# A change to a kernel

A Trainium2 kernel in Tile. Each change is traced through the code before it is run; then its result is given, and at the end why.

## The inputs

From the reference program:

~~~python
D_MODEL = 1024
BATCH = 1
SEQ = 512
DEPTH = 1
HEAD_DIM = 64
N_HEADS = D_MODEL // HEAD_DIM
DIL_HEADS = N_HEADS // 2
SB_HEADS = N_HEADS - DIL_HEADS
DIL_WIDTH = DIL_HEADS * HEAD_DIM
SB_WIDTH = SB_HEADS * HEAD_DIM
QKV_WIDTH = 3 * DIL_WIDTH + 3 * SB_WIDTH
DILATED_BRANCHES = ((128, 1), (512, 4), (2048, 16))
ROPE_DIM = HEAD_DIM // 4
ROPE_THETA = 500000.0
Q_BLOCK = 128
PEER_HEADS = 8
N_SUBKEYS = 128
N_EXPERTS = N_SUBKEYS * N_SUBKEYS
PEER_KEY_DIM = 256
PEER_TOPK = 16
TOKEN_BLOCK = 128
LN_EPS = 1e-5
DEEPNORM_ALPHA = (2.0 * DEPTH) ** 0.25
DEEPNORM_BETA = (8.0 * DEPTH) ** -0.25
kernel_name = "hybrid_dilated_stickbreak_peer_deepnorm"
_drawn_inputs = setup_inputs
def setup_inputs(seed: int = 0) -> dict:
    key = jax.random.key(seed)
    ks = jax.random.split(key, 12)
    f32 = jnp.float32
    x = jax.random.normal(ks[0], (BATCH, SEQ, D_MODEL), f32)
    col_scale = jnp.concatenate([
        jnp.ones((2 * DIL_WIDTH,), f32), jnp.full((DIL_WIDTH,), DEEPNORM_BETA, f32),
        jnp.ones((2 * SB_WIDTH,), f32), jnp.full((SB_WIDTH,), DEEPNORM_BETA, f32)])
    w_in = jax.random.normal(ks[1], (DEPTH, D_MODEL, QKV_WIDTH), f32) * (D_MODEL ** -0.5) * col_scale
    w_out = jax.random.normal(ks[2], (DEPTH, D_MODEL, D_MODEL), f32) * (D_MODEL ** -0.5) * DEEPNORM_BETA
    ln1_g = 1.0 + 0.02 * jax.random.normal(ks[3], (DEPTH, D_MODEL), f32)
    ln1_b = 0.02 * jax.random.normal(ks[4], (DEPTH, D_MODEL), f32)
    peer_wq = jax.random.normal(ks[5], (DEPTH, D_MODEL, PEER_HEADS * PEER_KEY_DIM), f32) * (D_MODEL ** -0.5)
    peer_sub_keys = jax.random.normal(ks[6], (DEPTH, PEER_HEADS, 2, N_SUBKEYS, PEER_KEY_DIM // 2), f32) \
        * ((PEER_KEY_DIM // 2) ** -0.5)
    peer_u = jax.random.normal(ks[7], (DEPTH, N_EXPERTS, D_MODEL), f32) * (D_MODEL ** -0.5)
    peer_v = jax.random.normal(ks[8], (DEPTH, N_EXPERTS, D_MODEL), f32) * DEEPNORM_BETA * (PEER_HEADS ** -0.5)
    ln2_g = 1.0 + 0.02 * jax.random.normal(ks[9], (DEPTH, D_MODEL), f32)
    ln2_b = 0.02 * jax.random.normal(ks[10], (DEPTH, D_MODEL), f32)
    return {"x": x, "w_in": w_in, "w_out": w_out, "ln1_g": ln1_g, "ln1_b": ln1_b,
            "peer_wq": peer_wq, "peer_sub_keys": peer_sub_keys, "peer_u": peer_u,
            "peer_v": peer_v, "ln2_g": ln2_g, "ln2_b": ln2_b}
def setup_inputs(seed=0):
    import zlib
    import numpy as np
    out = dict(_drawn_inputs(seed))
    spreads = {}
    factors = {}
    for name, (base, spread) in spreads.items():
        noise = np.random.default_rng([zlib.crc32(name.encode()), seed]).standard_normal(out[name].shape)
        drawn = base * np.exp(spread * noise) if base else spread * noise
        out[name] = __import__('jax').numpy.asarray(drawn.astype(out[name].dtype))
    for name, factor in factors.items():
        out[name] = (out[name] * factor).astype(out[name].dtype)
    return out
~~~

## The kernel

This version passes the check below.

~~~python
from contextlib import ExitStack
from itertools import cycle
import numpy as np
import concourse.bass as bass
import concourse.tile as tile
from concourse import mybir
from concourse._compat import with_exitstack
F32 = mybir.dt.float32
F32R = mybir.dt.float32r
BF16 = mybir.dt.bfloat16
I32 = mybir.dt.int32
U32 = mybir.dt.uint32
AF = mybir.ActivationFunctionType
OP = mybir.AluOpType
AX = mybir.AxisListType
PSUM = bass.MemoryType.PSUM
P = 128
S = 512
D = 1024
KD = D // P
NT = S // P
HD = 64
NH = 8
PH = 8
TOPK = 16
NSEL = PH * TOPK
ALPHA = float(np.float32(2.0 ** 0.25))
EPS = 1e-5
NEG = -1.0e30
FMIN = -3.0e38
CUTS = [16, 8, 5, 4, 3, 2, 2, 2] + [1] * 8
OFFS = [sum(CUTS[:i]) for i in range(16)]
NCAND = sum(CUTS)
def make_consts():
    half = 8
    inv_freq = (np.float32(500000.0) ** (-np.arange(half, dtype=np.float32) * np.float32(2.0) / np.float32(16))).astype(np.float32)
    ang = np.arange(S, dtype=np.float32)[:, None] * inv_freq[None, :]
    c, s_ = np.cos(ang), np.sin(ang)
    cs = np.concatenate([c, c, -s_, s_], axis=1).astype(np.float32)
    cs = np.ascontiguousarray(cs.reshape(NT, P, 32).transpose(1, 0, 2))
    t = np.arange(P)[:, None]
    s = np.arange(P)[None, :]
    blocks = []
    for delta in range(NT - 1, -1, -1):
        d = delta * P + t - s
        mult = ((d >= 0) & (d <= 128)).astype(np.float64) + ((d >= 0) & (d % 4 == 0)) + ((d >= 0) & (d % 16 == 0))
        with np.errstate(divide="ignore"):
            blocks.append(np.where(mult > 0, -np.log(mult), -NEG))
    mask_a = np.concatenate(blocks, axis=1).astype(np.float32)
    mask_b = np.where(t < s, 0.0, NEG).astype(np.float32)
    tri = np.where(t >= s, -1.0, 0.0).astype(np.float32)
    offs = np.array(OFFS, np.float32)
    doff = np.diff(np.array([0] + OFFS, np.float32))
    iota = np.arange(16, dtype=np.float32)
    small = np.concatenate([offs, doff, iota, np.arange(P, dtype=np.float32)])
    small = np.ascontiguousarray(np.broadcast_to(small[None, :], (P, 48 + P)).astype(np.float32))
    return {"c_cs": cs, "c_maska": mask_a, "c_maskb": mask_b, "c_tri": tri, "c_small": small,
            "c_ident": np.eye(P, dtype=np.float32)}
PARTS = (0,), (1, 2, 3)
SPAN = slice(0, P), slice(P, S)
ND = S - 2 * P
GRP = 16
NG32 = ND // GRP
CG = 8
TG = 4
LEAD = 36
KT = 6
MIXB = (5, 4, 2)
PRE0 = 64
QGATH = 3
QH = 2
PRE1 = 7
GSTEP = 24
GBUF = 3
GB1, GB2 = 5, 4
NG = 4 * P
GEND = P - 8
WBUF = 4
GST = 64
MAGIC = 12582912.0
PRE = 2 * P - 8
@with_exitstack
def build(ctx, nc, tc, a):
    def open_pool(stack, name, side, bufs=1, space=None):
        kw = {"space": space} if space is not None else {}
        return stack.enter_context(tc.tile_pool(name=name, bufs=bufs, side=side, **kw))
    const = open_pool(ctx, "const", "left")
    keep = open_pool(ctx, "keep", "left")
    ps_h = open_pool(ctx, "ps_h", "left", 2, PSUM)
    front = ctx.enter_context(ExitStack())
    ps_f = open_pool(front, "ps_f", "right", 1, PSUM)
    gat = open_pool(ctx, "gat", "right")
    rqs = ExitStack()
    rp = open_pool(rqs, "rp", "right")
    xsp = open_pool(rqs, "xsp", "right")
    wsp = open_pool(rqs, "wsp", "right")
    rq = open_pool(rqs, "rq", "right")
    wst = open_pool(ctx, "wst", "left", 2)
    qs = ExitStack()
    qkv = open_pool(qs, "qkv", "left")
    work = open_pool(qs, "work", "left", 2)
    qws = ExitStack()
    qw = open_pool(qws, "qw", "left")
    def high(pool, src, shape, nm, bufs=2):
        hi = pool.tile(shape, F32R, name=nm + "h", bufs=bufs)
        lo = pool.tile(shape, F32R, name=nm + "l", bufs=bufs)
        nc.scalar.activation(hi, src, AF.Copy)
        return hi, lo
    def low(src, parts):
        nc.vector.tensor_sub(parts[1], src, parts[0].bitcast(F32))
    def mm3(ps, ah, al, bh, bl, first, last, **kw):
        nc.tensor.matmul(ps, ah, bh, start=first, stop=False, **kw)
        nc.tensor.matmul(ps, ah, bl, start=False, stop=False, **kw)
        nc.tensor.matmul(ps, al, bh, start=False, stop=last, **kw)
    def wload(src, shape):
        w = wst.tile(shape, F32, name="w", bufs=WBUF)
        nc.sync.dma_start(w, src)
        parts = high(wsp, w, shape, "w")
        low(w, parts)
        return parts
    mm_banks = cycle(("m0", "m1", "m2"))
    def bank(nm):
        if nm == "mm":
            nm = next(mm_banks)
        return (ps_h if nm == "h" else ps_f).tile([P, 512], F32, name=nm, bufs=2 if nm == "h" else 1)
    def half_stats(r, st, i):
        nc.vector.bn_stats(st[:, i], r[:, i * 512:(i + 1) * 512])
    def stats_tile():
        return keep.tile([P, 2, 6], F32, name="st", bufs=4)
    def stats(st):
        s_ = stats_steps(st)
        next(s_)
        return next(s_)
    def stats_steps(st):
        mv = keep.tile([P, 2], F32, name="mv", bufs=2)
        nc.vector.bn_aggr(mv, st.rearrange("p a b -> p (a b)"))
        w = keep.tile([P, 4], F32, name="lw", bufs=2)
        nc.vector.tensor_scalar_add(w[:, 0:1], mv[:, 1:2], EPS)
        nc.scalar.activation(w[:, 1:2], w[:, 0:1], AF.Ln)
        nc.scalar.activation(w[:, 2:3], w[:, 1:2], AF.Exp, scale=-0.5)
        yield mv
        nc.vector.tensor_mul(w[:, 3:4], w[:, 2:3], w[:, 2:3])
        nc.vector.tensor_mul(w[:, 3:4], w[:, 3:4], w[:, 0:1])
        nc.vector.tensor_scalar(w[:, 3:4], w[:, 3:4], -0.5, 1.5, op0=OP.mult, op1=OP.add)
        nc.vector.tensor_mul(w[:, 2:3], w[:, 2:3], w[:, 3:4])
        yield mv, w[:, 2:3]
    def transpose4(src, nm="tr"):
        tr = bank(nm).rearrange("p (j t) -> p j t", j=4)
        for j in range(4):
            nc.tensor.transpose(tr[:, j], src[:, j * P:(j + 1) * P], ident)
        return tr
    nc.scalar.preload_act_table_set("natural_log_exp_and_others")
    ones = const.tile([P, 1], F32, name="ones")
    nc.vector.memset(ones, 1.0)
    x2 = keep.tile([P, NT, D], F32, name="x2")
    gate0 = keep.tile([P, NSEL], F32, name="gate0")
    eidx = [[keep.tile([P, NSEL // 2], I32, name=f"eidx{t}{e}") for e in range(2)] for t in range(2)]
    hg = keep.tile([P, NSEL], F32, name="hg")
    gate1 = keep.tile([P, NSEL], F32, name="gate1")
    hg1 = keep.tile([P, NSEL], F32, name="hg1")
    gd = tc.dram_tile([P, P // CG - 1, NG32 - 1, CG, GRP], F32, name="gd")
    xh = xsp.tile([P, KD, S - P], F32R, name="x2h")
    xl = xsp.tile([P, KD, S - P], F32R, name="x2l")
    x0f = xsp.tile([P, KD, P], F32, name="x0f")
    o0f = xsp.tile([P, KD, P], F32, name="o0f")
    kA = qkv.tile([P, 4, S], F32, name="kA")
    kB = qkv.tile([P, 4, S], F32, name="kB")
    qA, qB = {}, {}
    v = qkv.tile([P, NT, D], F32, name="v")
    ident = const.tile([P, P], F32, name="c_ident")
    cs = qw.tile([P, NT, 32], F32, name="c_cs")
    small = const.tile([P, 48 + P], F32, name="c_small")
    iota = small[:, 48:]
    smallb = const.tile([P, 48], BF16, name="smallb")
    def xs(tb, k):
        sl = slice((tb - 1) * P, tb * P)
        return xh[:, k, sl], xl[:, k, sl]
    def split_x(k, t):
        nc.scalar.activation(xh[:, k], t, AF.Copy)
        nc.vector.tensor_sub(xl[:, k], t, xh[:, k].bitcast(F32))
    def rotary(q, tb):
        c_ = cs[:, tb, None, :]
        t1 = qw.tile([P, NH, 16], F32, name="t1")
        t2 = qw.tile([P, NH, 16], F32, name="t2")
        nc.vector.tensor_mul(t1, q[:, :, 0:16], c_[:, :, 0:16].to_broadcast([P, NH, 16]))
        nc.vector.tensor_mul(t2[:, :, 0:8], q[:, :, 8:16], c_[:, :, 16:24].to_broadcast([P, NH, 8]))
        nc.vector.tensor_mul(t2[:, :, 8:16], q[:, :, 0:8], c_[:, :, 24:32].to_broadcast([P, NH, 8]))
        nc.vector.tensor_add(q[:, :, 0:16], t1, t2)
    def turn(q, dst):
        tr = bank("tr").rearrange("p (j t) -> p j t", j=4)
        for j in range(4):
            nc.tensor.transpose(tr[:, j], q[:, 2 * j:2 * j + 2].rearrange("p h d -> p (h d)"), ident)
        nc.scalar.activation(dst, tr, AF.Copy)
    GROUPS = ("rot", kA, 1.0), ("tok", 0, 1.0), ("rot", qA, -0.125), ("t", kB, 1.0), ("tok", 512, 1.0), ("t", qB, 0.125)
    def target(g, pair):
        dst = GROUPS[g][1]
        if isinstance(dst, dict):
            dst[pair] = qkv.tile([P, 4, len(PARTS[pair]) * P], F32, name=f"q{'AB'[dst is qB]}{pair}")
            return dst[pair]
        return dst if isinstance(dst, int) else dst[:, :, SPAN[pair]]
    def place_tok(tb, kind, dst, scale, ps):
        if kind == "tok":
            nc.scalar.activation(v[:, tb, dst:dst + 512], ps, AF.Copy)
            return
        q = qw.tile([P, NH, HD], F32, name="q", bufs=2)
        nc.scalar.activation(q.rearrange("p h d -> p (h d)"), ps, AF.Copy, scale=scale)
        if kind == "rot":
            rotary(q, tb)
        turn(q, dst)
    def project_block0():
        for g, (kind, _, scale) in enumerate(GROUPS):
            dst = target(g, 0)
            ps = bank("mm")
            wd, kn = (256, 4) if kind == "t" else (512, 2)
            for i in range(4):
                ch, kq = (i // 2, i % 2) if kind == "t" else (0, i)
                w = wst.tile([P, kn, wd], F32, name="w", bufs=WBUF)
                src = a["w_in"][g, i].rearrange("p (k c) -> p k c", k=kn)
                if g == i == 0:
                    for k in range(2):
                        (nc.scalar, nc.sync)[k].dma_start(w[:, k], src[:, k])
                        (nc.sync, nc.scalar)[k].dma_start(x0f[:, 2 * k:2 * k + 2], a["xT"][:, 2 * k:2 * k + 2, :P])
                    nc.scalar.dma_start(x0f[:, 4:], a["xT"][:, 4:, :P])
                else:
                    nc.sync.dma_start(w, src)
                for k in range(kn):
                    kk = kn * kq + k
                    nc.tensor.matmul(ps[:, ch * wd:(ch + 1) * wd], x0f[:, kk], w[:, k], start=kk == 0, stop=kk == KD - 1)
                yield
            if g == 0:
                for t, n_ in ((ident, "c_ident"), (cs, "c_cs"), (small, "c_small")):
                    nc.gpsimd.dma_start(t, a[n_])
            place_tok(0, kind, dst, scale, ps)
    def project_in():
        tbs = PARTS[1]
        n = len(tbs)
        for g, (kind, _, scale) in enumerate(GROUPS):
            dst = target(g, 1)
            pst = None if kind == "t" else [bank("mm") for _ in range(n)]
            wd, kn = (256, 4) if kind == "t" else (512, 2)
            for i in range(4):
                ch, kq = (i // 2, i % 2) if kind == "t" else (0, i)
                if g == 0:
                    for k in range(2):
                        t = qw.tile([P, 3 * P], F32, name="xt", bufs=2)
                        nc.sync.dma_start(t, a["xT"][:, 2 * kq + k, P:])
                        split_x(2 * kq + k, t)
                wh, wl = wload(a["w_in"][g, i].rearrange("p (k c) -> p k c", k=kn), [P, kn, wd])
                if kind == "t" and kq == 0:
                    pst = [bank("mm") for _ in range(2)]
                for k in range(kn):
                    kk = kn * kq + k
                    if kind == "t":
                        for j in range(2):
                            sl = slice(j * P, (j + 1) * P)
                            mm3(pst[j][:, :n * P], wh[:, k, sl], wl[:, k, sl], xh[:, kk], xl[:, kk], kk == 0, kk == KD - 1)
                    else:
                        for t in range(n):
                            mm3(pst[t], *xs(tbs[t], kk), wh[:, k], wl[:, k], kk == 0, kk == KD - 1)
                    if k < kn - 1:
                        yield
                if kind == "t" and kq == 1:
                    for j in range(2):
                        nc.scalar.activation(dst[:, 2 * ch + j], pst[j][:, :n * P], AF.Copy, scale=scale)
                yield
            if kind != "t":
                for t in range(n):
                    place_tok(tbs[t], kind, dst if kind == "tok" else dst[:, :, t * P:(t + 1) * P], scale, pst[t])
    def group(tb):
        st = {"po": bank("h")}
        for n_ in ("nm", "z", "rz"):
            st[n_] = work.tile([P, NH], F32, name=n_, bufs=3)
        return st
    def head_a(tb, h, st, tag):
        n = (tb + 1) * P
        rows = slice((h % 2) * 64, (h % 2) * 64 + 64)
        ps = bank(tag)
        nc.tensor.matmul(ps[:, :n], qA[tb > 0][rows, h // 2, max(tb - 1, 0) * P:max(tb, 1) * P], kA[rows, h // 2, :n], start=True, stop=True)
        yield
        s_ = work.tile([P, 512], F32, name="su", bufs=5)
        nc.vector.tensor_tensor_reduce(s_[:, :n], ps[:, :n], maska[:, (3 - tb) * P:], 1.0, 3.0e38,
                                       op0=OP.add, op1=OP.min, accum_out=st["nm"][:, h:h + 1])
        yield
        nc.scalar.activation(s_[:, :n], s_[:, :n], AF.Exp, bias=st["nm"][:, h:h + 1], scale=-1.0, accum_out=st["z"][:, h:h + 1])
        yield
        tr = ps.rearrange("p (b t) -> p b t", b=4)
        for kb in range(tb + 1):
            nc.tensor.transpose(tr[:, kb], s_[:, kb * P:(kb + 1) * P], ident)
        yield
        pT = s_.rearrange("p (b t) -> p b t", b=4)
        if tb == 3:
            nc.vector.tensor_copy(pT, tr)
        else:
            nc.scalar.activation(pT[:, :tb + 1], tr[:, :tb + 1], AF.Copy)
        yield
        for kb in range(tb + 1):
            nc.tensor.matmul(st["po"][:, h * HD:(h + 1) * HD], pT[:, kb], v[:, kb, h * HD:(h + 1) * HD], start=kb == 0, stop=kb == tb)
        yield
    def head_b(tb, h, st, tag):
        n = (tb + 1) * P
        rows = slice((h % 2) * 64, (h % 2) * 64 + 64)
        ps = bank(tag).rearrange("p (b t) -> p b t", b=4)
        for kb in range(tb + 1):
            nc.tensor.matmul(ps[:, kb], kB[rows, h // 2, kb * P:(kb + 1) * P], qB[tb > 0][rows, h // 2, max(tb - 1, 0) * P:max(tb, 1) * P],
                             start=kb == 0, stop=False, skip_group_check=True)
        nc.tensor.matmul(ps[:, tb], identb, maskb, start=False, stop=True, skip_group_check=True)
        yield
        zf = ps.rearrange("p b t -> p (b t)")[:, :n]
        u = work.tile([P, 512], F32, name="su", bufs=5)
        nc.scalar.activation(u[:, :n], zf, AF.Abs)
        nc.scalar.activation(u[:, :n], u[:, :n], AF.Exp, scale=-1.0)
        nc.scalar.activation(u[:, :n], u[:, :n], AF.Ln, bias=ones)
        yield
        nc.vector.scalar_tensor_tensor(u[:, :n], zf, 0.0, u[:, :n], op0=OP.max, op1=OP.add)
        yield
        nc.tensor.matmul(zf, tri, u[:, :n], start=False, stop=tb == 0, skip_group_check=True)
        for j in range(1, tb + 1):
            nc.tensor.matmul(zf[:, :n - j * P], mones, u[:, j * P:n], start=False, stop=j == tb, skip_group_check=True)
        yield
        nc.scalar.activation(u[:, :n], zf, AF.Exp)
        yield
        at = u.rearrange("p (b t) -> p b t", b=4)
        for kb in range(tb + 1):
            nc.tensor.matmul(st["po"][:, h * HD:(h + 1) * HD], at[:, kb], v[:, kb, 512 + h * HD:512 + (h + 1) * HD], start=kb == 0, stop=kb == tb)
        yield
    def close_a(st):
        o = work.tile([P, 512], F32, name="o", bufs=3)
        nc.vector.reciprocal(st["rz"], st["z"])
        nc.vector.tensor_mul(o.rearrange("p (h d) -> p h d", h=NH), st["po"].rearrange("p (h d) -> p h d", h=NH), st["rz"][:, :, None].to_broadcast([P, NH, HD]))
        return o
    def close_b(st):
        o = work.tile([P, 512], F32, name="o", bufs=3)
        nc.scalar.activation(o, st["po"], AF.Copy)
        return o
    def heads(tb, done, one, close, k0):
        st = group(tb)
        for h in range(NH):
            for _ in one(tb, h, st, next(tags)):
                pass
            yield
        done.append((close(st), tb, k0))
    def heads_a(tb, done):
        return heads(tb, done, head_a, close_a, 0)
    def heads_b(tb, done):
        return heads(tb, done, head_b, close_b, 4)
    def xcol(tb, ks):
        return x1[:, ks] if tb == 1 else xf[:, ks, (tb - 2) * P:(tb - 1) * P]
    def place(done):
        for o, tb, k0 in done:
            tr = transpose4(o)
            if tb:
                nc.scalar.activation(xcol(tb, slice(k0, k0 + 4)), tr, AF.Copy)
                continue
            nc.scalar.activation(o0f[:, k0:k0 + 4], tr, AF.Copy)
        done.clear()
    def epilogue(kind, tb, st):
        o = (close_a if kind == "a" else close_b)(st)
        yield
        place([(o, tb, 0 if kind == "a" else 4)])
        yield
    def attend_a(tb):
        done = []
        yield from heads_a(tb, done)
        place(done)
    def attend_b(tb):
        done = []
        yield from heads_b(tb, done)
        place(done)
    def x0(ks):
        return x0f[:, ks]
    def until(main, side, ratio):
        n = 0
        for _ in main:
            n += 1
            while n >= ratio:
                n -= ratio
                next(side, None)
    def chain(*steps):
        for s_ in steps:
            yield from s_
    def run(*steps):
        ratio = steps[-1] if isinstance(steps[-1], tuple) else (1,) * len(steps)
        for _ in mix(*steps[:len(ratio)], ratio):
            pass
    def mix(*steps):
        ratio = steps[-1]
        live = [(s_, r) for s_, r in zip(steps, ratio)]
        while live:
            for s_, r in list(live):
                for _ in range(r):
                    if next(s_, s_) is s_:
                        live.remove((s_, r))
                        break
                    yield
    def head(steps, n):
        for _ in range(n):
            if next(steps, steps) is steps:
                return
            yield
    sts = {}
    top, topi = {}, {}
    def add_out(tb, c, ps):
        sl = slice(c * 512, (c + 1) * 512)
        nc.vector.scalar_tensor_tensor(x2[:, tb, sl], x2[:, tb, sl], ALPHA, ps, op0=OP.mult, op1=OP.add)
        if c == 0:
            sts[tb] = stats_tile()
        half_stats(x2[:, tb], sts[tb], c)
    def wraw(src, shape):
        w = wst.tile(shape, F32, name="w", bufs=WBUF)
        nc.sync.dma_start(w, src)
        return w
    def project_first():
        for c in range(2):
            ps = bank("h")
            for kq in range(4):
                w = wraw(a["w_out"][c, kq], [P, 2, 512])
                for k in range(2):
                    kk = 2 * kq + k
                    nc.tensor.matmul(ps, o0f[:, kk], w[:, k], start=kk == 0, stop=kk == KD - 1)
                yield
            add_out(0, c, ps)
    wo, ln1 = {}, []
    def load_out():
        for c in range(2):
            for kq in range(4):
                wo[c, kq] = wop.tile([P, 2, 512], F32, name=f"wo{c}{kq}")
                nc.scalar.dma_start(wo[c, kq], a["w_out"][c, kq])
                yield
        for n in ("ln1_g", "ln1_b"):
            ln1.append(wop.tile([P, D], F32, name=n))
            nc.scalar.dma_start(ln1[-1], a[n].to_broadcast([P, D]))
            yield
    def project_out(tb):
        for c in range(2):
            ps = bank(("m2", "tr")[c])
            for kq in range(4):
                for k in range(2):
                    kk = 2 * kq + k
                    nc.tensor.matmul(ps, xcol(tb, kk), wo[c, kq][:, k], start=kk == 0, stop=kk == KD - 1)
                yield
            if c == 0:
                yield
            add_out(tb, c, ps)
    def normalize(tb):
        t = [] if tb == 0 else ln1
        if tb == 0:
            for n in ("ln1_g", "ln1_b"):
                t.append(wst.tile([P, D], F32, name="w", bufs=WBUF))
                nc.sync.dma_start(t[-1], a[n].to_broadcast([P, D]))
        r = x2[:, tb]
        s_ = stats_steps(sts[tb])
        mv = next(s_)
        halves = [slice(g * 512, (g + 1) * 512) for g in range(2)]
        for sl in halves:
            nc.vector.scalar_tensor_tensor(r[:, sl], r[:, sl], mv[:, 0:1], t[0][:, sl], op0=OP.subtract, op1=OP.mult)
        if tb:
            yield
        mv, rs = next(s_)
        for sl in halves:
            nc.vector.scalar_tensor_tensor(r[:, sl], r[:, sl], rs, t[1][:, sl], op0=OP.mult, op1=OP.add)
        yield
        for g in range(2):
            tr = transpose4(r[:, g * 512:(g + 1) * 512], "a" if g and tb == 0 else "tr")
            ks = slice(4 * g, 4 * g + 4)
            if tb:
                nc.scalar.activation(xcol(tb, ks), tr, AF.Copy)
            else:
                nc.scalar.activation(x0(ks), tr, AF.Copy)
        yield
    def topk16(tb, i, sc):
        for _ in topk_ops(tb, i, sc):
            pass
    def topk_ops(tb, i, sc):
        s2 = rq.tile([P, P], F32, name="s2", bufs=3)
        nc.vector.max(top[tb][:, i, 0:8], sc)
        yield
        nc.vector.max_index(topi[tb][:, i, 0:8], top[tb][:, i, 0:8], sc)
        yield
        nc.vector.match_replace(s2, top[tb][:, i, 0:8], sc, FMIN)
        yield
        nc.vector.max(top[tb][:, i, 8:16], s2)
        yield
        nc.vector.max_index(topi[tb][:, i, 8:16], top[tb][:, i, 8:16], s2)
        yield
    def keys(c):
        skT = rq.tile([P, 2, P], F32, name="skT", bufs=2)
        nc.sync.dma_start(skT, a["skT"][:, 2 * c:2 * c + 2])
        return skT
    def tops(tbs):
        for tb in tbs:
            p = r1 if tb == 1 else rp
            top[tb] = p.tile([P, 16, 16], F32, name=f"top{tb}")
            topi[tb] = p.tile([P, 16, 16], U32, name=f"topi{tb}")
    def query_first():
        tops((0,))
        ws = [wraw(a["peer_wq"][:, 0, kh], [P, 4, 256]) for kh in range(2)]
        for c in range(8):
            skT = keys(c)
            sc = rq.tile([P, 3, P], F32, name="sc", bufs=2)
            for j in range(2):
                sl = slice(j * P, (j + 1) * P)
                ps = bank("h")[:, :P]
                for kk in range(KD):
                    nc.tensor.matmul(ps, ws[kk // 4][:, kk % 4, sl], x0(kk), start=kk == 0, stop=kk == KD - 1)
                qT = rq.tile([P, 3 * P], F32, name="qT", bufs=2)[:, :P]
                nc.scalar.activation(qT, ps, AF.Copy)
                psc = bank("ab"[j])[:, :P]
                nc.tensor.matmul(psc, qT, skT[:, j], start=True, stop=True)
                nc.scalar.activation(sc[:, j], psc, AF.Copy)
            if c < 7:
                ws = [wraw(a["peer_wq"][:, c + 1, kh], [P, 4, 256]) for kh in range(2)]
            for j in range(2):
                topk16(0, 2 * c + j, sc[:, j])
            yield
    wqt, skt, qps, qts, scs = {}, {}, {}, {}, {}
    def load_q(c):
        if c < 8:
            for kh in range(2):
                wqt[c, kh] = wq.tile([P, 4, 256], F32, name="wq", bufs=4)
                nc.sync.dma_start(wqt[c, kh], a["peer_wq"][:, c, kh])
            skt[c] = keys(c)
    def q_mm(it, tbs):
        c, j = it // 2, it % 2
        if it not in qps:
            qps[it] = bank("ab"[j])[:, :3 * P]
        fresh = 1 in tbs
        for kk in range(KD):
            w = wqt[c, kk // 4][:, kk % 4, j * P:(j + 1) * P]
            if fresh:
                nc.tensor.matmul(qps[it][:, :P], w, x1[:, kk], start=kk == 0, stop=kk == KD - 1, skip_group_check=True)
            lo, hi = max(tbs[0], 2), tbs[-1] + 1
            nc.tensor.matmul(qps[it][:, (lo - 1) * P:(hi - 1) * P], w, xf[:, kk, (lo - 2) * P:(hi - 2) * P], start=False, stop=kk == KD - 1, skip_group_check=True)
    def q_copy(it):
        qts[it] = rq.tile([P, 3 * P], F32, name="qT", bufs=2)
        nc.scalar.activation(qts[it], qps.pop(it), AF.Copy)
    def q_scores(it):
        qT, skT = qts.pop(it), skt[it // 2]
        psc = bank(("m0", "m1")[it % 2])[:, :3 * P]
        for t in range(3):
            sl = slice(t * P, (t + 1) * P)
            nc.tensor.matmul(psc[:, sl], qT[:, sl], skT[:, it % 2], start=True, stop=True)
        scs[it] = rq.tile([P, 3, P], F32, name="sc", bufs=3)
        nc.scalar.activation(scs[it].rearrange("p t n -> p (t n)"), psc, AF.Copy)
    def route_steps(tb, h0=0, n=PH):
        hs = slice(h0, h0 + n)
        ks = slice(h0 * 16, (h0 + n) * 16)
        NK = n * 16
        def rt(shape, nm, dt=F32):
            return rq.tile(shape, dt, name=nm, bufs=1)
        tv = top[tb].rearrange("p (h c) k -> p h c k", c=2)[:, hs]
        topf = rt([P, n, 2, 16], "topf")
        nc.vector.tensor_copy(topf.rearrange("p h c k -> p (h c k)"), topi[tb][:, 2 * h0:2 * (h0 + n)].rearrange("p i k -> p (i k)"))
        topb = rt([P, n, 16], "topb", BF16)
        nc.vector.tensor_copy(topb, topf[:, :, 1])
        cand = rt([P, n, NCAND], "cand")
        for i in range(8):
            c = CUTS[i]
            nc.vector.tensor_add(cand[:, :, OFFS[i]:OFFS[i] + c], tv[:, :, 1, 0:c], tv[:, :, 0, i:i + 1].to_broadcast([P, n, c]))
        nc.vector.tensor_add(cand[:, :, OFFS[8]:NCAND], tv[:, :, 0, 8:16], tv[:, :, 1, 0:1].to_broadcast([P, n, 8]))
        yield
        best = rt([P, n, 16], "best")
        posu = rt([P, n, 16], "posu", U32)
        def best_ops(h):
            c2 = rq.tile([P, NCAND], F32, name="c2", bufs=2)
            nc.vector.max(best[:, h, 0:8], cand[:, h])
            yield
            nc.vector.max_index(posu[:, h, 0:8], best[:, h, 0:8], cand[:, h])
            yield
            nc.vector.match_replace(c2, best[:, h, 0:8], cand[:, h], FMIN)
            yield
            nc.vector.max(best[:, h, 8:16], c2)
            yield
            nc.vector.max_index(posu[:, h, 8:16], best[:, h, 8:16], c2)
            yield
        for h in range(0, n, 2):
            for i, _ in enumerate(mix(best_ops(h), best_ops(h + 1), (1, 1))):
                if i in (4, 9):
                    yield
        gt_ = (gate0, gate1)[tb][:, ks].rearrange("p (h k) -> p h k", h=n) if tb < 2 else rt([P, n, 16], "gate")
        pos = rt([P, NK], "pos")
        nc.vector.tensor_copy(pos, posu.rearrange("p h k -> p (h k)"))
        t64 = rt([P, n, 16], "t64")
        nc.vector.tensor_scalar_mul(t64, topf[:, :, 0], 64.0)
        posb = rt([P, NK], "posb", BF16)
        nc.vector.tensor_copy(posb, pos)
        d0 = rt([P, n, 16], "d0")
        nc.vector.tensor_sub(d0[:, :, 1:16], t64[:, :, 1:16], t64[:, :, 0:15])
        nc.vector.tensor_copy(d0[:, :, 0:1], t64[:, :, 0:1])
        nc.vector.tensor_sub(gt_, best, best[:, :, 0:1].to_broadcast([P, n, 16]))
        nc.vector.tensor_add(d0, d0, small[:, None, 16:32].to_broadcast([P, n, 16]))
        yield
        i1 = rt([P, NK], "i1")
        i2 = rt([P, NK], "i2")
        bo = rt([P, NK], "bo")
        bob = rt([P, NK], "posb", BF16)
        H2 = PH // 2
        HS = H2 * 16
        big = [P, H2, 16, 16]
        for e in range(n // H2):
            sl = slice(e * HS, (e + 1) * HS)
            geb = rt([P, HS, 16], "eq", BF16)
            nc.vector.tensor_tensor(geb, posb[:, sl, None].to_broadcast([P, HS, 16]), smallb[:, None, 0:16].to_broadcast([P, HS, 16]), op=OP.is_ge)
            yield
            ge = (rq if tb else wst).tile([P, HS, 16], F32, name="w", bufs=1 if tb else WBUF)
            nc.vector.tensor_mul(ge.rearrange("p (h k) j -> p h k j", h=H2), geb.rearrange("p (h k) j -> p h k j", h=H2),
                                 d0[:, e * H2:(e + 1) * H2, None, :].to_broadcast(big))
            yield
            nc.vector.reduce_sum(bo[:, sl], ge, axis=AX.X)
            yield
        nc.scalar.activation(gt_, gt_, AF.Exp)
        gz = rt([P, n], "gz")
        nc.vector.reduce_sum(gz, gt_, axis=AX.X)
        nc.vector.tensor_sub(bo, bo, pos)
        nc.vector.reciprocal(gz, gz)
        nc.vector.tensor_scalar(i1, bo, 1.0 / 64.0, MAGIC, op0=OP.mult, op1=OP.add)
        nc.vector.tensor_mul(gt_, gt_, gz[:, :, None].to_broadcast([P, n, 16]))
        nc.vector.tensor_scalar(i1, i1, MAGIC, None, op0=OP.subtract)
        nc.vector.scalar_tensor_tensor(bob, i1, 64.0, bo, op0=OP.mult, op1=OP.subtract)
        for e in range(n // H2):
            sl = slice(e * HS, (e + 1) * HS)
            eq = rt([P, HS, 16], "eq", BF16)
            nc.vector.tensor_tensor(eq, bob[:, sl, None].to_broadcast([P, HS, 16]), smallb[:, None, 32:48].to_broadcast([P, HS, 16]), op=OP.is_equal)
            yield
            eqv = eq.rearrange("p (h k) j -> p h k j", h=H2)
            nc.vector.tensor_mul(eqv, eqv, topb[:, e * H2:(e + 1) * H2, None, :].to_broadcast(big))
            yield
            for w_ in (8, 4, 2):
                nc.vector.tensor_add(eq[:, :, :w_], eq[:, :, :w_], eq[:, :, w_:2 * w_])
            nc.vector.tensor_add(i2[:, sl], eq[:, :, 0], eq[:, :, 1])
            yield
        if tb < 2:
            for e in range(h0 // H2, (h0 + n) // H2):
                sl = slice(e * HS - h0 * 16, (e + 1) * HS - h0 * 16)
                nc.vector.scalar_tensor_tensor(eidx[tb][e], i1[:, sl], float(P), i2[:, sl], op0=OP.mult, op1=OP.add)
            return
        tr = bank("tr").rearrange("p (j t) -> p j t", j=4)
        for j, s_ in enumerate((i1, i2, gt_.rearrange("p h k -> p (h k)"))):
            nc.tensor.transpose(tr[:, j], s_, ident)
        s1 = rp.tile([P, P], BF16, name="s1", bufs=2)
        sg = rp.tile([P, 2, P], F32, name="sg", bufs=2)
        nc.scalar.activation(s1, tr[:, 0], AF.Copy)
        nc.scalar.activation(sg, tr[:, 1:3], AF.Copy)
        gate[tb] = s1, sg
        yield
    def load_x2():
        for tb in range(NT):
            nc.sync.dma_start(x2[:, tb], a["x"][tb * P:(tb + 1) * P])
            yield
    gus = {}
    yg = []
    g2 = []
    sets = (gate0, hg), (gate1, hg1)
    def gather(n):
        tb, kind, j = n // (2 * P), n // P % 2, n % P
        u = gat.tile([P, D], F32, name="g", bufs=GB1) if not g2 or n % (GB1 + GB2) < GB1 else g2[0].tile([P, D], F32, name="g2", bufs=GB2)
        nc.gpsimd.indirect_dma_start(out=u, out_offset=None, in_=a["peer_v" if kind else "peer_u"],
                                     in_offset=bass.IndirectOffsetOnAxis(ap=eidx[tb][j // 64][:, j % 64:j % 64 + 1], axis=0))
        return u
    def gather_use(n, u):
        tb, kind, j = n // (2 * P), n // P % 2, n % P
        gate_, hs = sets[tb]
        x = x2[:, tb]
        if kind == 0:
            nc.vector.scalar_tensor_tensor(u, u, 1.0, x, op0=OP.mult, op1=OP.mult, accum_out=hs[:, j:j + 1])
            if j == P - 1:
                nc.scalar.activation(hs, hs, AF.Gelu)
                nc.vector.tensor_scalar_mul(x, x, ALPHA)
            return
        if j == 0:
            nc.vector.tensor_mul(hs, hs, gate_)
        if j == 1:
            nc.vector.tensor_scalar_mul(yg[0], u, hs[:, j:j + 1])
        else:
            acc = (x, yg[0])[j % 2]
            nc.vector.scalar_tensor_tensor(acc, u, hs[:, j:j + 1], acc, op0=OP.mult, op1=OP.add)
        if kind and j == P - 1:
            nc.vector.tensor_add(x, x, yg[0])
    done = issued = 0
    limit = 0
    def gathers(n):
        nonlocal done, issued
        while done < n:
            ahead_ = GB1 + GB2 if g2 else GB1
            while issued < min(done + ahead_ - 1, limit):
                gus[issued] = gather(issued)
                issued += 1
            gather_use(done, gus.pop(done))
            done += 1
            yield
    pb = project_block0()
    run(head(pb, 12))
    def wcl(name, shape):
        t = work.tile(shape, F32, name=name, bufs=1)
        nc.gpsimd.dma_start(t, a[name])
        return t
    maska = wcl("c_maska", [P, NT * P])
    tri = wcl("c_tri", [P, P])
    maskbf = work.tile([P, 512], F32, name="su", bufs=5)[:, :P]
    nc.gpsimd.dma_start(maskbf, a["c_maskb"])
    identb = work.tile([P, P], BF16, name="identb", bufs=1)
    nc.vector.tensor_copy(identb, ident)
    nc.vector.tensor_copy(smallb, small[:, :48])
    maskb = work.tile([P, P], BF16, name="maskb", bufs=1)
    nc.vector.tensor_copy(maskb, maskbf)
    mones = work.tile([P, P], F32, name="mones", bufs=1)
    nc.vector.memset(mones, -1.0)
    us, usp, gls, vs, vsp, acts, gts, gate = {}, {}, {}, {}, {}, {}, {}, {}
    steps = [(tb, t) for tb in (2, 3) for t in range(0, P, TG)]
    NS = len(steps)
    hot1, hot, hot2, gps, stages = {}, {}, {}, {}, {}
    def one_hot_b(s):
        if s < NS:
            tb, t = steps[s]
            hot1[s] = gb.tile([P, P, TG], BF16, name="o1b", bufs=GBUF)
            nc.vector.tensor_tensor(hot1[s], gate[tb][0][:, None, t:t + TG].to_broadcast([P, P, TG]), iob, op=OP.is_equal)
    def one_hot_2(s):
        if s < NS:
            tb, t = steps[s]
            hot2[s] = gb.tile([P, TG, P], F32, name="o2")
            nc.vector.tensor_tensor(hot2[s], gate[tb][1][:, 0, t:t + TG, None].to_broadcast([P, TG, P]),
                                    iota[:, None, :].to_broadcast([P, TG, P]), op=OP.is_equal)
    def gated(s):
        if s < NS:
            tb, t = steps[s]
            o1b = hot1.pop(s)
            hot[s] = gb.tile([P, TG, P], F32, name="o1", bufs=GBUF)
            for j in range(TG):
                nc.scalar.activation(hot[s][:, j], o1b[:, :, j], AF.Copy, scale=gate[tb][1][:, 1, t + j:t + j + 1])
    def g_mm(s):
        o1, o2 = hot.pop(s), hot2.pop(s)
        gps[s] = bank(("a", "b", "mm", "mm", "mm")[s % 5])
        for j in range(TG):
            nc.tensor.matmul(gps[s][:, j * P:(j + 1) * P], o2[:, j], o1[:, j], start=True, stop=True)
    def g_out(s):
        gi, t0 = s * TG // GRP, s * TG % GRP
        if t0 == 0:
            stages[0] = stg.tile([P, P, GRP], F32, name="stage") if gi < NG32 - 1 else glast
        nc.scalar.activation(stages[0][:, :, t0:t0 + TG], gps.pop(s).rearrange("p (j i) -> p i j", j=TG), AF.Copy)
        if t0 + TG == GRP and gi < NG32 - 1:
            for i, e in ((CG, GST), (GST, P)):
                nc.sync.dma_start(gd[:, i // CG - 1:e // CG - 1, gi], stages[0][:, i:e].rearrange("p (g c) t -> p g c t", c=CG))
            nc.scalar.activation(gts[0][:, gi], stages[0][:, :CG], AF.Copy)
    def load_u(c):
        if c < P:
            us[c] = wst.tile([P, KD, P], F32, name="w", bufs=WBUF)
            nc.sync.dma_start(us[c], a["uT"][c])
    def gelu(c, ps):
        if c % 2 == 0:
            gls[c // 2] = up.tile([P, 2, ND], F32, name="gl", bufs=LEAD // 2 + 2)
        nc.scalar.activation(gls[c // 2][:, c % 2], ps[:, :ND], AF.Gelu)
    hps = {}
    def h_part(c, k0, k1):
        if k0 == 0:
            hps[c] = ps_h.tile([P, 512], F32, name="h", bufs=2)
        for k in range(k0, k1):
            nc.tensor.matmul(hps[c][:, :ND], us[c][:, k], xf[:, k], start=k == 0, stop=k == KD - 1)
        if k1 == KD:
            del us[c]
    def h_mm(c):
        if c < P:
            h_part(c, 0, KD)
            gelu(c, hps.pop(c))
    ahead = iter([(c, k) for c in range(LEAD) for k in range(KD)])
    def run_ahead(n):
        out = None
        for _ in range(n):
            nxt_ = next(ahead, None)
            if nxt_ is None:
                break
            c, k = nxt_
            if c == k == 0:
                for i in range(3):
                    load_u(i)
            if k == 0:
                load_u(c + 3)
                if c and c - 1 in hps:
                    out = c - 1
            h_part(c, k, k + 1)
        if out is not None:
            gelu(out, hps.pop(out))
    tags = cycle("ab")
    proj = project_in()
    run(pb, attend_a(0), load_x2(), (3, 2, 1))
    tags = cycle(("a", "b", "mm", "mm", "mm"))
    run(attend_b(0))
    run(project_first())
    tags = cycle("ab")
    norm = normalize(0)
    next(norm)
    run(head(proj, 3))
    run(norm)
    first = query_first()
    run(head(first, 4))
    run(first, route_steps(0, 0, 4), (1, 6))
    rest = []
    limit = PRE0 + GB1 - 1
    early = gathers(PRE0)
    until(mix(route_steps(0, 4, 4), head(early, PRE1), (2, 1)), proj, 1)
    run(head(early, 12), head(proj, 8), (3, 2))
    run(early, proj, chain(heads_a(1, rest), heads_a(2, rest)), MIXB)
    qws.close()
    rqs.close()
    xf = open_pool(ctx, "xfp", "right").tile([P, KD, 2 * P], F32, name="xf")
    g2.append(open_pool(ctx, "g2", "right"))
    yg.append(g2[0].tile([P, D], F32, name="yg"))
    r1s = ExitStack()
    r1 = open_pool(r1s, "r1", "right")
    rp = open_pool(rqs, "rp", "right")
    wqs = ExitStack()
    x1 = open_pool(wqs, "x1p", "right").tile([P, KD, P], F32, name="x1")
    wos = ExitStack()
    wop = open_pool(wos, "wop", "right")
    limit = 2 * P
    gs = gathers(NG)
    place(rest)
    def load_g(c):
        if c < P and c % CG == 0:
            gts[c // CG] = gtp[c // CG % 2].tile([P, NG32 - 1, CG, GRP], F32, name="gt")
            if c:
                nc.sync.dma_start(gts[c // CG], gd[:, c // CG - 1])
    def load_v(c):
        if c >= P:
            return
        vs[c] = vq.tile([P, D], F32, name="v", bufs=3)
        nc.sync.dma_start(vs[c], a["peer_v"][c * P:(c + 1) * P])
    with tc.manual_schedule():
        def take(n):
            for _ in head(gs, n):
                pass
        tasks = [(kind, tb, h) for kind, tb, h in
                 [("a", 3, 0), ("a", 3, 1)] + [x_ for g_ in range(4) for x_ in (("b", 1, 2 * g_), ("b", 1, 2 * g_ + 1), ("a", 3, g_ + 2))]
                 + [("a", 3, 6), ("a", 3, 7)] + [("b", tb, h) for tb in (2, 3) for h in range(NH)]]
        NTASK = len(tasks)
        live, sts_, after = {}, {}, []
        fill = iter(())
        lo_ = load_out()
        for i in range(-1, NTASK + 2):
            def go(j):
                if 0 <= j < NTASK:
                    next(live[j])
            next(lo_, None)
            new = i + 1 < NTASK
            if new:
                kind, tb, h = tasks[i + 1]
                if h == 0:
                    sts_[kind, tb] = group(tb)
                live[i + 1] = (head_a if kind == "a" else head_b)(tb, h, sts_[kind, tb], ("a", "b", "m0", "m1")[(i + 1) % 4])
                go(i + 1)
            go(i)
            for g_ in list(after):
                if next(g_, g_) is g_:
                    after.remove(g_)
            if new:
                go(i + 1)
            next(fill, None)
            go(i - 1)
            go(i - 1)
            take(3 if i >= 24 else 2 if i >= 14 else i % 4 > 0)
            next(fill, None)
            if i >= 2:
                go(i - 2)
                kind, tb, h = tasks[i - 2]
                if h == NH - 1:
                    after.append(epilogue(kind, tb, sts_[kind, tb]))
            if (fill_at := {16: 1, 28: 2}.get(i)):
                fill = chain(fill, project_out(fill_at), normalize(fill_at))
        for g_ in after:
            for _ in g_:
                take(2)
        for _ in fill:
            pass
        qs.close()
        up = open_pool(ctx, "up", "left")
        qls = ExitStack()
        wq = open_pool(qls, "wq", "left")
        rq = open_pool(qls, "rq", "left")
        tops(PARTS[1])
        load_q(0)
        for _ in project_out(3):
            take(1)
        norm = normalize(3)
        next(norm)
        take(1)
        next(norm)
        q_mm(0, (1, 2))
        q_mm(1, (1, 2))
        take(1)
        run(norm)
        wos.close()
        for it in range(18):
            if it < 16:
                if it % 2 == 0:
                    load_q(it // 2 + 1)
                q_mm(it, (3,) if it < 2 else (1, 2, 3))
                q_copy(it)
            if 1 <= it <= 16:
                q_scores(it - 1)
            if it >= 2:
                ops = [topk_ops(tb, it - 2, scs[it - 2][:, t]) for t, tb in enumerate(PARTS[1])]
                for r in range(5):
                    for o_ in ops:
                        next(o_)
                    if r < QGATH:
                        take(1)
            else:
                take(2)
            run_ahead(QH)
        qls.close()
        wqs.close()
        glast = open_pool(ctx, "gls", "left").tile([P, P, GRP], F32, name="glast")
        gtp = {0: open_pool(ctx, "gt0", "left")}
        stg = open_pool(ctx, "stg", "left", 2)
        rq = open_pool(rqs, "rq", "right")
        gb = open_pool(rqs, "gb", "right", 2)
        iob = gb.tile([P, P, TG], BF16, name="iob", bufs=1)
        nc.vector.tensor_copy(iob, iota[:, :, None].to_broadcast([P, P, TG]))
        load_g(0)
        for i, _ in enumerate(route_steps(2)):
            if i < 13 or i in (17, 19):
                run_ahead(KD)
            if i % 3 == 1:
                take(1)
        run_ahead(KD)
        run_ahead(KD)
        take(3)
        one_hot_b(0)
        one_hot_b(1)
        gated(0)
        one_hot_2(0)
        third, late = route_steps(3), route_steps(1)
        vq = open_pool(ctx, "vq", "left", 2)
        for n in range(3):
            load_v(n)
        for s in range(NS):
            one_hot_b(s + 2)
            gated(s + 1)
            one_hot_2(s + 1)
            if next(third, third) is third:
                if s % 2 == 0 or next(late, late) is late:
                    run(head(gs, 1))
            g_mm(s)
            if s:
                g_out(s - 1)
            run_ahead(1 + (s % 2 == 0))
        run(late)
        limit = NG
        g_out(NS - 1)
        rqs.close()
        r1s.close()
        gtp[1] = open_pool(ctx, "gt1", "left")
        vp = open_pool(ctx, "vp", "left", 2)
        def split_v(c, part=3):
            if c < P:
                if part & 1:
                    k = c % 3 if c >= P - 9 else 0
                    if k:
                        pool, nm, n = ((gat, "g", GB1), (g2[0], "g2", GB2))[k - 1]
                        vsp[c] = [pool.tile([P, D], F32R, name=nm, bufs=n) for _ in range(2)]
                    else:
                        vsp[c] = [vp.tile([P, D], F32R, name="v" + s_, bufs=3) for s_ in "hl"]
                    nc.scalar.activation(vsp[c][0], vs[c], AF.Copy)
                if part & 2:
                    low(vs.pop(c), vsp[c])
        for c, k in ahead:
            if k == 0:
                load_u(c + 3)
            h_part(c, k, KD)
            if c - 1 in hps:
                gelu(c - 1, hps.pop(c - 1))
            for _ in range(KD - 1 - k):
                next(ahead)
            for _ in head(gs, 3):
                pass
        gelu(LEAD - 1, hps.pop(LEAD - 1))
        split_v(0)
        front.close()
        ps_y = open_pool(ctx, "ps_y", "right", 1, PSUM)
        yps = [[ps_y.tile([P, 512], F32, name=f"y{t}{h}") for h in range(2)] for t in range(2)]
        def act_prep(c, n, part=3):
            if part & 1:
                gl = gls[c // 2][:, c % 2:c % 2 + n]
                g4 = gl.rearrange("p n (a b) -> p n a b", b=GRP)
                nc.vector.tensor_mul(g4[:, :, :-1], g4[:, :, :-1], gts[c // CG][:, :, c % CG:c % CG + n].rearrange("p a n b -> p n a b"))
                nc.vector.tensor_mul(gl[:, :, ND - GRP:], gl[:, :, ND - GRP:], glast[:, c:c + n])
                if c >= P - 12:
                    ah, al = (up.tile([P, 2, ND], F32R, name="gl", bufs=LEAD // 2 + 2) for _ in range(2))
                else:
                    hl = vp.tile([P, 2, 2 * ND], F32R, name="a", bufs=2)
                    ah, al = hl[:, :, :ND], hl[:, :, ND:]
                nc.scalar.activation(ah, gl, AF.Copy)
                for i in range(n):
                    acts[c + i] = ah[:, i], al[:, i]
                pre_a[c] = ah, al, gl
            if part & 2:
                ah, al, gl = pre_a.pop(c)
                nc.vector.tensor_sub(al, gl, ah.bitcast(F32))
        def y_mm(t, c, halves=(0, 1)):
            ah, al = (x_[:, t * P:(t + 1) * P] for x_ in acts[c])
            vh, vl = vsp[c]
            terms = (ah, vh), (ah, vl), (al, vh)
            for n, (s_, w_) in enumerate(terms):
                for hf in halves:
                    nc.tensor.matmul(yps[t][hf], s_, w_[:, hf * 512:(hf + 1) * 512],
                                     start=c == 0 and n == 0, stop=c == P - 1 and n == len(terms) - 1)
        def final(tb):
            sls = [slice(hf * 512, (hf + 1) * 512) for hf in range(2)]
            st = stats_tile()
            if tb < 2:
                y = x2[:, tb]
                for hf in range(2):
                    half_stats(y, st, hf)
                yield
            else:
                y = wst.tile([P, D], F32, name="w", bufs=WBUF)
                for hf, sl in enumerate(sls):
                    nc.vector.scalar_tensor_tensor(y[:, sl], x2[:, tb, sl], ALPHA, yps[tb - 2][hf], op0=OP.mult, op1=OP.add)
                    half_stats(y, st, hf)
                    yield
            mv, rs = stats(st)
            yield
            for sl in sls:
                nc.vector.scalar_tensor_tensor(y[:, sl], y[:, sl], mv[:, 0:1], ln2[0][:, sl], op0=OP.subtract, op1=OP.mult)
                nc.vector.scalar_tensor_tensor(y[:, sl], y[:, sl], rs, ln2[1][:, sl], op0=OP.mult, op1=OP.add)
                (nc.gpsimd if tb < 2 else nc.sync).dma_start(a["out"][tb * P:(tb + 1) * P, sl], y[:, sl])
                yield
        pre_a = {}
        act_prep(0, 2)
        todo2 = iter(())
        def spent(b, e):
            return 0.16 * (e - b) + 0.84 * max(0, min(e, P - LEAD) - b)
        pre = done
        nxt = {"v": 1, "a": 2, "l": 3}
        def upto(kind, last, use):
            now = list(range(nxt[kind], min(last, P - 1) + 1))
            nxt[kind] += len(now)
            for c in now:
                use(c)
            return now
        def upto_a(last):
            now = []
            while nxt["a"] <= min(last, P - 1):
                c = nxt["a"]
                n = 2
                nxt["a"] += n
                act_prep(c, n, 1)
                now.append((c, n))
            return now
        def split_all(c):
            ext = max(0, c - (P - 11))
            nv = upto("v", min(c + 5, c + 1 + (c > P - LEAD) + ext), lambda k: split_v(k, 1))
            na = upto_a(c + 1 + max(0, ext - 1))
            for k in nv:
                split_v(k, 2)
            for k in na:
                act_prep(*k, 2)
        for c in range(P - KT):
            split_all(c)
            goal = min(NG, pre - (-(NG - pre) * spent(0, c) // spent(0, GEND)))
            if done < goal:
                for _ in gathers(int(goal)):
                    pass
                if done == NG:
                    todo2 = chain(todo2, final(1))
            next(todo2, None)
            h_mm(c + LEAD)
            for t in range(2):
                y_mm(t, c)
            load_u(c + LEAD + 3)
            load_g(c + 4)
            upto("l", nxt["v"] + 2, load_v)
            if c == P - LEAD:
                nc.scalar.preload_act_table_set("natural_log_exp_and_others")
                todo2 = final(0)
                ln2 = []
                for n in ("ln2_g", "ln2_b"):
                    ln2.append(wst.tile([P, D], F32, name="w", bufs=WBUF))
                    nc.sync.dma_start(ln2[-1], a[n].to_broadcast([P, D]))
        upto("l", P, load_v)
        for c in range(P - KT, P):
            split_all(c)
        run(todo2)
        for t in range(2):
            for hfs in ((0, 1),) if t == 0 else ((0,), (1,)):
                for c in range(P - KT, P):
                    y_mm(t, c, hfs)
            run(final(t + 2))
def by_tile(w, g):
    if g in (3, 4):
        return w.reshape(2, 4, P, 2, 256).transpose(3, 0, 2, 1, 4).reshape(4, P, 1024)
    return w.reshape(4, 2, P, 512).transpose(0, 2, 1, 3).reshape(4, P, 1024)
def layout(inputs):
    f = {k: np.asarray(v) for k, v in inputs.items()}
    x = f["x"].reshape(S, D)
    arr = {
        "x": x,
        "xT": x.T.reshape(KD, P, S).transpose(1, 0, 2),
        "w_in": np.stack([by_tile(f["w_in"].reshape(D, 6, 512)[:, g], g) for g in (1, 2, 0, 4, 5, 3)]),
        "w_out": f["w_out"].reshape(4, 2, P, 2, 512).transpose(3, 0, 2, 1, 4),
        "peer_wq": f["peer_wq"].reshape(2, 4, P, 8, 256).transpose(2, 3, 0, 1, 4),
        "skT": f["peer_sub_keys"].reshape(16, P, P).transpose(2, 0, 1),
        "peer_u": f["peer_u"].reshape(P * P, D),
        "peer_v": f["peer_v"].reshape(P * P, D),
        "uT": f["peer_u"].reshape(P, P, KD, P).transpose(0, 3, 2, 1),
    }
    for n in ("ln1_g", "ln1_b", "ln2_g", "ln2_b"):
        arr[n] = f[n].reshape(1, D)
    arr.update(make_consts())
    return {k: np.ascontiguousarray(v) for k, v in arr.items()}
def kernel(**inputs):
    import concourse.bacc as bacc
    from concourse.bass_utils import run_bass_kernel_spmd
    nc = bacc.Bacc("TRN2", target_bir_lowering=False, num_devices=1)
    arrays = layout(inputs)
    aps = {n: nc.dram_tensor(n, v.shape, mybir.dt.from_np(v.dtype), kind="ExternalInput").ap() for n, v in arrays.items()}
    aps["out"] = nc.dram_tensor("out", (S, D), F32, kind="ExternalOutput").ap()
    with tile.TileContext(nc) as tc:
        build(nc, tc, aps)
    r = run_bass_kernel_spmd(nc, [arrays], core_ids=[0])
    return r.results[0]["out"].reshape(1, S, D)
~~~

## The check

Each version is built for the chip and then run in the instruction-level simulator with its race detector on. The run must end, and the outputs must be finite and agree with the reference within bounds. A version can fail by a data race, a semaphore race, a deadlock, NaN or inf, wrong values, a read of memory that it has not written, or a refusal by the build. The simulator fills memory that was never written with NaN and refuses most reads of bytes that still belong to an earlier tile. Tile gives a tile its slot at its first write; tiles of one tag take their slots in the order in which the code first writes them, while other ready work may be reordered; a deadlock over slots is found when the kernel is built.

## Change 1, to the kernel above

~~~diff
--- before.py
+++ after.py
@@ -74,7 +74,7 @@
 GBUF = 3
 GB1, GB2 = 5, 4
 NG = 4 * P
-GEND = P - 8
+GEND = P - 12
 WBUF = 4
 GST = 64
 MAGIC = 12582912.0
@@ -1027,7 +1027,7 @@
         act_prep(0, 2)
         todo2 = iter(())
         def spent(b, e):
-            return 0.16 * (e - b) + 0.84 * max(0, min(e, P - LEAD) - b)
+            return 0.32 * (e - b) + 0.68 * max(0, min(e, P - LEAD) - b)
         pre = done
         nxt = {"v": 1, "a": 2, "l": 3}
         def upto(kind, last, use):
~~~

### Trace

1. The hunks.
 - Hunk 1: `GEND = P - 12`, from 120 to 116. It is read only in the divisor of `goal`.
 - Hunk 2: `spent` changes its weights from 0.16/0.84 to 0.32/0.68. It sets how many gathers each trip of `for c in range(P - KT)` traces. The tiles touched through it are `g` (5 slots), `g2` (4 slots), `hg1`, `yg` and `x2[:, 1]`, and it sets the trip at which `final(1)` is chained. No shape, tag or bank is edited.

2. The new curve, by hand. `P - LEAD` is 92. The divisor `spent(0, 116)` is 0.32·116 + 0.68·92 = 37.12 + 62.56 = 99.68; formerly 19.2 + 77.28 = 96.48.
 - c = 0: spent is 0, goal = `pre`, and nothing is traced.
 - c = 50: 50/99.68 = 0.502 of `NG - pre`.
 - c = 92: 92/99.68 = 0.923, formerly 0.954.
 - c = 115: 99.36/99.68 = 0.9968, rounded up by the double negation.
 - c = 116: the ratio is 1.
 The pace is a little slower up to 92 and roughly double after it.

3. Are all 512 gathers still traced? The loop runs c to 121, and 116 lies inside it. At c = 116 the numerator is -(NG-pre)·99.68 divided by the same float. A rounding error could only push the floor to -(NG-pre) or one lower, and `min(NG, ...)` cuts the latter. From 117 on the ratio exceeds 1. So `done` reaches 512 by c = 116, and `if done == NG:` is met once, inside `if done < goal:`. `final(1)` is chained exactly once, and `run(todo2)` drains it.

4. Does `final(0)` read `x2[:, 0]` too early? `todo2 = final(0)` is set at c = 92 and its body starts at c = 93. The block's last add, `nc.vector.tensor_add(x, x, yg[0])`, comes at n = 255. The goal at 92 is pre + 0.923·(512 - pre), at least 472 for any `pre`. Closed with room.

5. Does the second `Gelu` move past the preload of the log/exp set at c = 92? It fires at n = 383, so the goal must reach 384. From `pre` = 256 that takes half the remainder, spent 49.8, near c = 50. Even with `pre` at 64, the count forced by `early`, the share is 320/448 = 0.714, c = 71. It stays ahead of the preload.

6. Does the tail collide with the `split_v` tiles that share tags with the gathers? `k = c % 3 if c >= P - 9 else 0` first borrows at chunk 119. `split_all(c)` reaches up to `c + 1 + 1 + ext`, with `ext = max(0, c - 117)`. At c = 116 it reaches 118, and at c = 117 it reaches 119, 119 % 3 = 2, tag `g2`. The gathers end at c = 116 or before, so no gather tile is requested after the first borrowed one. The former schedule had them interleaved up to about 119 or 120. The new one separates them.

7. Can the gather ring itself stall? `issued < min(done + ahead_ - 1, limit)` with 9 slots keeps at most 8 outstanding. The slot wanted by gather n + 9 was freed by `gather_use(n)`, which was traced earlier. Each wait therefore points backwards in trace order, however many uses fall in one trip.

8. Output DMAs of `final(0)` sit on the GpSimd queue near c = 95 and 96, and more gathers now follow them. Those DMAs wait on vector instructions traced before them, and later gather uses are traced after. No backward edge arises. `final(1)` begins near c = 115 or 116 instead of around 120. It reads `ln2`, loaded at c = 92, and `x2[:, 1]`, complete when `done == NG`. It writes `y` in place and takes no `w` slot, while its `st` comes from a ring of four with older readers already traced. The two `ln2` tiles still leave two `w` slots for `final(2)` and `final(3)`.

9. Arithmetic: gathers keep the order 0 to 511 and the same two accumulators `(x, yg[0])[j % 2]`, so rounding is the same. Scaling by `ALPHA` still sits at j = 127 of kind 0. The matmuls into `yps` are not touched, so no PSUM bank gains an accessor.

10. Weighing: only pacing moves. The riskiest altered access is `final(1)` reading `x2[:, 1]` earlier; `if done == NG:` closes it. Next is the sharing of `g` and `g2`, closed by the first borrow at c = 117, after the gathers end at 116 at the latest. No fault was found, so the forecast is a pass.

Verdict before the run: it passes the check (chance of passing: 96 in 100).

### Result

The version passed the check. It also gave the right result on a Trainium2 chip.

## Why change 1 passed

A near version deadlocked:

~~~text
DeadlockException: Deadlock detected!
Tile g2_11658 (needed by I-11665, InstTensorTensor from kernel.py::110) is waiting for a slot of tag 'g2' (without tag= or offset=, a tile's tag is its name) of pool 'g2' (bufs=4); all of that tag's slots are held by g2_11480, g2_11503, g2_11531, g2_11657.
Tile v_11680 (needed by I-11681, InstDMACopy from kernel.py::825) is waiting for a slot of tag 'v' (without tag= or offset=, a tile's tag is its name) of pool 'vq' (bufs=3); all of that tag's slots are held by v_11609, v_11634, v_11655.
If the tiles on a line above must be live at the same time, raise bufs= for their tag or give some of them another tag.
[cut]
~~~

From that version to this one:

~~~diff
--- before.py
+++ after.py
@@ -75,5 +75,5 @@
 GB1, GB2 = 5, 4
 NG = 4 * P
-GEND = P - 8
+GEND = P - 12
 WBUF = 4
 GST = 64
~~~

The easiest place to break is the first `split_v` tile that borrows a gather slot. `split_all(c)` runs before the gathers of its trip; at c = 117 it reaches chunk 119, where 119 % 3 = 2 takes two `g2` tiles of `GB2` = 4. This block is inside `tc.manual_schedule()`, and a gather use left for trip 117 or later is traced after that borrow.

With `GEND = P - 12`, the ratio is 1 at c = 116, so `done` is 512 before that borrow.

The near version divided by `spent(0, 120)` = 100.96. After trip 116 the ratio was 99.68/100.96 = 0.9873, leaving floor(0.01268·(`NG - pre`)) gathers unused: three or more once `NG - pre` is at least 237. Gathers 509, 510 and 511 have n % 9 = 5, 6, 7, all `g2`. Three of them plus the high half fill four slots, and the low half, written by the `tensor_sub` in `low`, waits for uses traced after it. That fits the message: three older `g2` tiles, `g2_11657`, and a waiting `InstTensorTensor`. The message does not name their writers, but only `gather` and `split_v` take tag `g2`, `split_v` takes it in pairs, and the three older numbers are spaced apart. The gathers traced before the loop sum to `pre` = 232, which leaves floor(0.01268·280) = 3.

The kernel before the change left at most two: 0.64/96.48·448 is below 3. The rule, a slot at first write and a build-time deadlock, comes from the stated checker and the message.

The trace in hindsight. The forecast was right. Step 6 decided it: the first borrow is at c = 117, the gathers end by c = 116.

Part of step 6 is false: "The former schedule had them interleaved up to about 119 or 120". `issued` runs eight ahead, and at most two gathers were unused after trip 116, so all 512 were already requested before the first borrow. Only uses remained, and they ended by 119 at the latest: 0.16/96.48·448 is below 1. The hazard is slots still held by unused gathers, not later requests.

The tile list of step 1 is short: with `pre` = 232, below 256, the loop also traces the last gathers of block 0, which touch `hg` and `x2[:, 0]`. Step 4 covers the one later read that matters.

Step 10 ranked `final(1)` above this sharing; the near run shows the sharing was the sharper risk. The pass settles the doubts on slots, and the chip run gave the right result.

To carry over. When a pacing constant moves the last uses of a ring whose tag other tiles later borrow, count the tiles still unused at the first borrow, by tag, and compare that plus the borrowed tiles with `bufs`.
